# A change to a kernel

A Trainium2 kernel in Tile. Each change is traced through the code before it is run; then its result is given, and at the end why.

## The inputs

From the reference program:

~~~python
D_MODEL = 1024
BATCH = 1
SEQ = 256
DEPTH = 2
GRID_W = 64
CTX_LEN = 256
Q_BLOCK = 128
ROPE_BASE = 10000.0
EPS = 1e-6
MLA_HEADS = 8
MLA_NOPE = 64
MLA_ROPE = 32
MLA_QK = MLA_NOPE + MLA_ROPE
MLA_V = 64
MLA_Q_RANK = 384
MLA_KV_RANK = 256
GQA_HEADS = 8
GQA_KV_HEADS = 2
GQA_GROUP = GQA_HEADS // GQA_KV_HEADS
GQA_DIM = 64
FOUR_GROUPS = 4
FOUR_GROUP_DIM = 128
FOUR_WIDTH = FOUR_GROUPS * FOUR_GROUP_DIM
D_FF = 2816
CONV_W = 3
N_BRANCH = 3
KV_COLS = MLA_KV_RANK + MLA_ROPE + 2 * GQA_KV_HEADS * GQA_DIM
Q_COLS = MLA_Q_RANK + GQA_HEADS * GQA_DIM
FOUR_START = KV_COLS + Q_COLS
GATE_START = FOUR_START + FOUR_WIDTH
IN_COLS = GATE_START + N_BRANCH * D_MODEL
A_HEADS = 8
A_HEAD_DIM = 64
A_WIDTH = A_HEADS * A_HEAD_DIM
DILATED_PATTERNS = ((128, 1), (512, 4), (2048, 16))
A_HALF_STEPS = 64
A_BLOCK = 64
REL_BUCKETS = 32
REL_MAX_DISTANCE = 1024
B_HEADS = 4
B_KEY_DIM = 128
B_VAL_DIM = 256
B_K_WIDTH = B_HEADS * B_KEY_DIM
B_V_WIDTH = B_HEADS * B_VAL_DIM
CHUNK = 32
def setup_inputs(seed=0):
    out = dict(first_inputs(seed))
    for name, value in second_inputs(seed + 1).items():
        if name != "x":
            out[name + "_2"] = value
    return out
def setup_inputs(seed=0):
    import zlib
    import numpy as np
    out = dict(_drawn_inputs(seed))
    spreads = {}
    factors = {'ctx': 2.968,
     'b_mod': 3.808,
     'g_norm1': 8.0,
     'g_norm2': 6.056,
     'g_cq': 8.0,
     'g_ckv': 8.0,
     'g_qn_mla': 8.0,
     'g_kn_mla': 8.0,
     'g_qn_gqa': 8.0,
     'g_kn_gqa': 8.0,
     'conv_b': 8.0,
     'gla_gate_up_2': 2.674,
     'gla_gate_bias_2': 7.741,
     'gla_norm_2': 28.764,
     'hgrn_lower_bounds_2': 8.0,
     'hgrn_norm_2': 25.542,
     'rel_bias_2': 8.0}
    for name, (base, spread) in spreads.items():
        noise = np.random.default_rng([zlib.crc32(name.encode()), seed]).standard_normal(out[name].shape)
        drawn = base * np.exp(spread * noise) if base else spread * noise
        out[name] = __import__('jax').numpy.asarray(drawn.astype(out[name].dtype))
    for name, factor in factors.items():
        out[name] = (out[name] * factor).astype(out[name].dtype)
    return out
~~~

## The kernel

This version passes the check below. Parts that the changes do not touch are left out, as marked.

~~~python
import math
from contextlib import ExitStack
import numpy as np
import concourse.bass as bass
import concourse.tile as tile
from concourse import mybir
from concourse._compat import with_exitstack
F32 = mybir.dt.float32
F32R = mybir.dt.float32r
I32 = mybir.dt.int32
AF = mybir.ActivationFunctionType
ALU = mybir.AluOpType
# ... lines 13 to 15 left out
P = 128
D = 1024
KD = D // P
SEQ = 256
# ... lines 20 to 31 left out
def constants():
# ... lines 33 to 42 left out
    def rope(rot):
        n_f = rot // 4
        row = np.repeat(np.arange(SEQ // 64, dtype=np.float32), 64)
# ... lines 46 to 71 left out
    def __init__(self, nc, name, a, slack=0):
# ... lines 73 to 88 left out
        (a, b, _), (c, d, _) = (s.indices(n) for s, n in zip(ix, self.shape))
# ... lines 90 to 99 left out
def setup(nc, inputs):
    arrays, packs, A = {}, [], {}
    def put(name, a):
        a = np.ascontiguousarray(a)
        arrays[f"{name}_dram"] = a
        A[name] = nc.dram_tensor(f"{name}_dram", a.shape, mybir.dt.from_np(a.dtype), kind="ExternalInput").ap()
# ... lines 106 to 136 left out
def tile_kernel(ctx: ExitStack, tc: tile.TileContext, A, C, out):
    nc = tc.nc
    def pool(name, bufs=1, space=None, side=None, stack=ctx):
# ... lines 140 to 146 left out
        return stack.enter_context(tc.tile_pool(name=name, bufs=bufs, **kw))
# ... lines 148 to 155 left out
    last_ops = {}
    def psum(shape, tag="acc"):
        return ps.tile(shape, F32, tag=tag, name=tag, bufs=PBUFS[tag])
    BUFS = {"w": 8, "t": 20, "acc": 2, "wraw": 4, "wspl": 4}
    PBUFS = {"acc": 5, "tp": 2, "po": 1}
    def sc(shape, name, tag="w", bufs=None, dt=F32):
        return scr.tile(shape, dt, tag=tag, name=name, bufs=bufs or BUFS[tag])
# ... lines 163 to 172 left out
    RAW = 1024
    def wload(src):
        k, c = src.shape[0] // P, src.shape[1]
        raw = wp.tile([P, RAW], F32, tag="wraw", name="wraw", bufs=BUFS["wraw"])
        v = raw[:, : k * c].rearrange("p (k c) -> p k c", k=k)
        first = load_after.pop() if load_after else None
        with tc.issue_after(first.ins) if first else ExitStack():
            last_ops["load"] = nc.sync.dma_start(out=v, in_=src.part())
        return v
    load_after = []
    def wsplit(v, into=None):
        k, c = v.shape[1], v.shape[2]
        if into is not None:
            hi, lo = into if isinstance(into, list) else (into[:, 0], into[:, 1])
# ... lines 187 to 190 left out
        act, dve = held.pop() if held else (None, None)
        with tc.issue_after(act.ins) if act else ExitStack():
            nc.scalar.copy(out=w(hi), in_=v)
        with tc.issue_after(dve.ins) if dve else ExitStack():
# ... lines 195 to 197 left out
    def hold(n):
        held[:] = [(last_ops["act"], last_ops["dve"])] * n
    def mm3(o, lh, ll, rh, rl, first, last):
        nc.tensor.matmul(o, lh, rh, start=first, stop=False)
        nc.tensor.matmul(o, lh, rl, start=False, stop=False)
        last_ops["pe"] = nc.tensor.matmul(o, ll, rh, start=False, stop=last)
    def proj_fm_steps(w, c0, ncols, act, evict, T):
        ah, al = act
        K = w.shape[0] // P
        cr = min(512, RAW // K // P * P)
        cp = min(256, 1024 // K // P * P)
        for cb in range(0, ncols, cr):
            cw = min(cr, ncols - cb)
            raw = wload(w[:, c0 + cb : c0 + cb + cw])
            for pc in range(0, cw, cp):
                pw = min(cp, cw - pc)
                wh, wl = wsplit(raw[:, :, pc : pc + pw])
                for c in range(0, pw, P):
                    o = psum([P, 512])
                    for k in range(K):
                        mm3(o[:, :T], wh[:, k, c : c + P], wl[:, k, c : c + P], ah(k), al(k), k == 0, k == K - 1)
                    evict((cb + pc + c) // P, o[:, :T])
                    yield
    def proj_fm(*a):
        for _ in proj_fm_steps(*a):
            pass
    def fm_half(ws, act, os_, a, ks=range(KD), n=256):
        ah, al = act
        sl = slice(a, a + n)
        for o, (wh, wl) in zip(os_, ws):
            for k in ks:
                mm3(o[:, sl], wh[:, k], wl[:, k], ah(k)[:, sl], al(k)[:, sl], k == 0, k == KD - 1)
            yield
    def tm_half(ws, n, act, tts, evict, os_=None, k=0):
        ah, al = act
        os_ = os_ or [psum([P, 512]) for _ in tts]
        for wh, wl in ws:
# ... lines 235 to 239 left out
            yield
# ... lines 241 to 243 left out
    def halves_last(ws, act, evict):
        ah, al = act
        for a in (0, 256):
            ct = 0
            for wh, wl in ws():
                K, cp = wh.shape[1], wh.shape[2]
                for c in range(0, cp, P):
                    o = psum([P, 512])
# ... lines 252 to 256 left out
                    yield
    def chain(*gens):
        for g in gens:
            yield from g
    def beside(work, bg, skip=0):
        for i, _ in enumerate(work):
            if i >= skip:
                next(bg, None)
    def pipeline(units, fill=None, every=1):
        n = max(len(u) for u in units)
        for s in range(len(units) + n - 1):
# ... lines 268 to 270 left out
            if fill is not None and s % every == 0:
                next(fill, None)
    def proj_tm_steps(w, c0, widths, act, tts, evict):
        ah, al = act
        K = w.shape[0] // P
        for wi, n in enumerate(widths):
            os_ = [psum([P, 512]) for _ in tts]
            kr = min(KD, RAW // n)
            kp = min(4, 1024 // n)
            for k0 in range(0, K, kr):
                raw = wload(w[k0 * P : min(K, k0 + kr) * P, c0 : c0 + n])
                for k1 in range(0, raw.shape[1], kp):
                    kn = min(kp, raw.shape[1] - k1)
                    wh, wl = wsplit(raw[:, k1 : k1 + kn, :])
# ... lines 285 to 289 left out
                    if k0 + k1 + kn < K:
                        yield
# ... lines 292 to 294 left out
            yield
    def proj_tm(*a):
        for _ in proj_tm_steps(*a):
            pass
    def to_hilo(hi, lo, src):
        last_ops["act"] = nc.scalar.copy(out=hi, in_=src)
        last_ops["dve"] = nc.vector.tensor_tensor(out=lo, in0=src, in1=hi.bitcast(F32), op=ALU.subtract)
    def rsqrt_cols(ss, n, mul, eps, name):
# ... lines 303 to 305 left out
        last_ops["pow"] = nc.gpsimd.tensor_tensor(out=r[:, :n], in0=t[:, :n], in1=mhalf[:, :n], op=ALU.pow)
        return r[:, :n]
    def transposed(src_tiles, dst_evict, rows=P):
        o = psum([P, 512], tag="tp")
        for j, s in enumerate(src_tiles):
            last_ops["tp"] = nc.tensor.transpose(o[: s.shape[1], j * P : j * P + s.shape[0]], s, ident[: s.shape[0], : s.shape[0]])
        dst_evict(o)
# ... lines 313 to 326 left out
    pick = const1("pick", [P, 2, 32])
    nc.vector.memset(pick, 0.0)
    for v in range(2):
        nc.vector.memset(pick[:, v, v : v + 1], 1.0)
    par, rowbc = [], []
    for l in range(DEPTH):
        t = const1(f"par{l}", [P, 245])
        par.append(
            dict(bm=t[:, 0:48], g1=t[:, 48:56], g2=t[:, 56:64], gcq=t[:, 64:67], gckv=t[:, 67:69], cb=t[:, 69:113],
                 cw=t[:, 113:245].rearrange("p (j c) -> p j c", j=3), all=t)
        )
        rb = const1(f"rowbc{l}", [P, 320])
        rowbc.append(dict(qm=rb[:, 0:96], km=rb[:, 96:192], qg=rb[:, 192:256], kg=rb[:, 256:320], all=rb))
    def after(t, x):
        t = t.rearrange("p a b -> p (a b)") if len(t.shape) == 3 else t
        nc.vector.tensor_copy(out=t[:, 0:1], in_=x[: t.shape[0], 0:1])
    def load_par(l):
        small.dma_start(out=par[l]["all"], in_=A["par"][l])
        small.dma_start(out=rowbc[l]["all"], in_=A["rows"][l].partition_broadcast(P))
        for n, w in (("qm", 96), ("qg", 64)):
            nc.vector.tensor_scalar(out=rowbc[l][n], in0=rowbc[l][n], scalar1=w ** -0.5, scalar2=None, op0=ALU.mult)
    rope = const1("rope", [P, 2, 192])
    modT = [const1(f"mod{l}", [P, 48, 2]) for l in range(DEPTH)]
    class Mod:
# ... lines 351 to 357 stand in the diff
                if k == 0:
                    self.acc = [self.src.tile([P, 1024], F32, tag=f"macc{v}", name="macc", bufs=2) for v in vs]
                raw = self.src.tile([P, 2, 1024], F32, tag="mraw", name="mraw", bufs=self.bufs)
                nc.sync.dma_start(
                    out=raw, in_=A["w_mod"][l, k * P : (k + 2) * P, g * 1024 : (g + 1) * 1024].rearrange("(j p) c -> p j c", p=P)
                )
                for j in range(2):
                    for v in vs:
                        a, c = self.acc[v], cT[:, k + j, v : v + 1]
                        if k + j == 0:
                            p = nc.vector.tensor_scalar(out=a, in0=raw[:, j], scalar1=c, scalar2=None, op0=ALU.mult)
                        else:
# ... lines 370 to 390 stand in the diff
                    in0=o2[:, :256].rearrange("p (b j r) -> p b j r", b=2, j=4)[:, :, :, 0:2],
# ... lines 392 to 398 stand in the diff
            po_mod[:] = [psum([P, 512], tag="po")[:, :256]]
        (o,) = po_mod
        for k in ks:
            tag = ("whi", "wlo")[k % 2]
            raw = wp.tile([P, 1024], F32, tag=tag, name="mraw0", bufs=BUFS["wspl"])
            with tc.issue_after(last_ops["load"].ins) if "load" in last_ops else ExitStack():
                last_ops["load"] = nc.sync.dma_start(out=raw, in_=A["w_mod0"][h, k])
            for j in range(4):
                last_ops["pe"] = nc.tensor.matmul(
                    o[32 * j : 32 * j + 32, :], cT[:, k, :], raw[:, j * 256 : j * 256 + 256], start=(k == 0), stop=(k == KD - 1)
                )
        if ks[-1] < KD - 1:
            return
        t = sc([P, 512], "modrow")[:, :256]
        nc.scalar.copy(out=t, in_=o)
        def ev(o2):
# ... lines 415 to 419 left out
                    in1=par[0]["bm"][:, sl].rearrange("p (i b) -> p b i", i=2).unsqueeze(3).to_broadcast([P, 2, 2, 2]), op=ALU.add,
                )
        transposed([t[:, b * P : (b + 1) * P] for b in range(2)], ev)
    class Squares:
        def __init__(self, apart=True):
            self.acc = sc([P, 512], "nacc", tag="acc")
            self.last, self.apart = {}, apart
        def add(self, k, a, T):
            sl = slice(a, a + T)
            if k == 0:
                nc.scalar.activation(out=self.acc[:, sl], in_=X[k][:, sl], func=AF.Square)
                return
            sq = sc([P, 512], "nsq")
            nc.scalar.activation(out=sq[:, :T], in_=X[k][:, sl], func=AF.Square)
# ... lines 434 to 440 stand in the diff
                nc.tensor.matmul(o[:, i : i + 1], self.acc[:, t : t + P], ones[:, 0:1], start=True, stop=not self.apart)
                if self.apart:
                    last_ops["pe"] = nc.tensor.matmul(o[:, i : i + 1], self.last[t], ones[:, 0:1], start=False, stop=True)
    def norm_factor(acc, t0, t1, res, tag="acc", slack=0):
        nt = (t1 - t0) // P
        o = psum([P, 512], tag="po")
        acc.columns(o, t0, t1)
        r = rsqrt_cols(o[:, :nt], nt, 1.0 / D, EPS, "nr")
        dg = sc([P, 4, P], "ndiag")
        nc.vector.tensor_tensor(
            out=dg[:, :nt, :], in0=ident.unsqueeze(1).to_broadcast([P, nt, P]), in1=r.unsqueeze(2).to_broadcast([P, nt, P]), op=ALU.mult
        )
        for _ in range(1 + slack):
            yield
        rb = psum([P, 512], tag=tag)
        with tc.issue_after(last_ops["pe"].ins) if "pe" in last_ops else ExitStack():
# ... lines 457 to 463 stand in the diff
        w = 1 if a == 0 else 0
# ... lines 465 to 471 stand in the diff
        nc.vector.scalar_tensor_tensor(
            out=ab[:, kk], in0=modT[l][:, s0 + KD : s0 + 2 * KD, w][:, kk], scalar=1.0, in1=g[:, kk], op0=ALU.add, op1=ALU.mult
        )
        for k in ks:
            A_, B_ = ab[:, k : k + 1], modT[l][:, s0 + k, w : w + 1]
            t = sc([P, 512], "nt")[:, :256]
            if scaled:
                with tc.issue_after(half0.ins) if a else ExitStack():
                    nc.vector.tensor_scalar(out=t, in0=X[k][:, sl], scalar1=A_, scalar2=None, op0=ALU.mult)
            else:
                nc.vector.scalar_tensor_tensor(out=t, in0=X[k][:, sl], scalar=A_, in1=res[0][:, :256], op0=ALU.mult, op1=ALU.mult)
            last_ops["act"] = nc.scalar.activation(out=hh[:, k, sl], in_=t, func=AF.Identity, bias=B_, scale=1.0)
            last_ops["dve"] = nc.vector.scalar_tensor_tensor(out=hl[:, k, sl], in0=t, scalar=B_, in1=hh[:, k, sl].bitcast(F32), op0=ALU.add, op1=ALU.subtract)
            if k % 2:
                yield
# ... lines 487 to 495 left out
    rb = []
    for _ in norm_factor(acc0, 0, 512, rb):
        pass
    for k in range(KD):
        nc.vector.tensor_tensor(out=X[k], in0=X[k], in1=rb[0], op=ALU.mult)
# ... lines 501 to 520 left out
    norm1 = {}
    def layer(l):
        full = l == 0
        q0 = 0 if full else 256
        T = 512 - q0
        nb = 512 // T
        qtts = list(range(q0 // P, 4))
        W = {n: A[n][l] for n in ("w_in", "w_uq", "w_ukv", "w_br_mla", "w_br_gqa", "w_four", "w_o", "w_up", "w_down")}
        pr, rb = par[l], rowbc[l]
        segs = [(a, 1 if a == 0 else 0) for a in range(q0, 512, 256)]
        hh, hl = hts
        if l:
            for _ in norm1[l]:
                pass
            norm1b = norm_steps(l, 0, accs[l], 256)
        act_all = (lambda k: hh[:, k, :], lambda k: hl[:, k, :])
        act_q = (lambda k: hh[:, k, q0:], lambda k: hl[:, k, q0:])
        dr = {n: drp.tile([4 * P, 512], F32, tag=f"dr{n}", name=f"dr{n}", bufs=2) for n in ("four", "gqa", "mla")}
        xas = ExitStack()
        xap = None if full else pool("xa", stack=xas)
        att = ExitStack()
        qk = pool(f"qk{l}", stack=att, side="right")
        KTg = qk.tile([P, 512], F32, name="KTg")
        QTg = qk.tile([P, 4, T], F32, name="QTg")
        Vg = qk.tile([P, 4, 128], F32, name="Vg")
        krope = qk.tile([P, 4, 32], F32, name="krope")
# ... lines 547 to 550 left out
        cqh = pk.tile([P, 3, T], F32R, name="cqh")
        cql = pk.tile([P, 3, T], F32R, name="cql")
        def ev_rank(hi, lo, gain, ssq, n):
            def ev(ct, o):
# ... lines 555 to 566 left out
            return ev
        def rank_rstd(ssq, nt, width, name):
            o = psum([P, 512], tag="po")
# ... lines 570 to 576 left out
        def drain():
            if pend:
                pipeline(list(pend))
                pend.clear()
        def ev_kvg(tt, wi, o):
            nc.scalar.copy(out=krope[:, tt, :], in_=o[:, 0:32])
            nc.scalar.copy(out=Vg[:, tt, :], in_=o[:, 160:288])
# ... lines 584 to 586 left out
            def b():
                head_scale(k, 2, 64, r, rb["kg"])
                if tt >= 2:
                    rope_apply(k, 2, 0, 32, rope[:, tt - 2, 64:192])
            def c():
                transposed([k.rearrange("p h n -> p (h n)")], lambda o2: nc.scalar.copy(out=KTg[:, tt * P : (tt + 1) * P], in_=o2[:, :P]))
            pend.append([b, c])
        ssk = sc([P, 512], "ssk", tag="acc", bufs=2)
        slot = lambda tag, n: qk.tile([P, n, 2, 1024], F32R, tag=tag, name="wstay")
        kt_, qt_, vm_ = slot("KT", 2), slot("QT", 3 - nb), slot("Vm", 1)
        stay = [vm_[:, 0], kt_[:, 0], kt_[:, 1], qt_[:, 0], qt_[:, 1] if full else None]
        w_in = W["w_in"]
        def load_ck():
            return [wsplit(wload(w_in[:, j * P : j * P + P]), stay[3 * j] if full else None) for j in range(2)]
        w_kvg = []
        ck = [psum([P, 512]) for _ in range(2)]
        if full:
            kvg = [psum([P, 512], tag="tp" if t == 3 else "acc") for t in range(4)]
            def half(h, parts):
                w_h = []
                for a, b, into in parts:
                    load_after.append(last_ops["load"])
                    w_h.append(wsplit(wload(w_in[(4 * h + a) * P : (4 * h + b) * P, 256:544]), into))
                for a in (0, 256):
                    for _ in norm_steps(0, 0, None, a, True, range(4 * h, 4 * h + 4)):
# ... lines 612 to 617 left out
            load_after.append(last_ops["load"])
            w_ck = load_ck()
            first_mod(1, range(4, KD))
            with tc.issue_after(last_ops["pe"].ins):
                for _ in fm_half(w_ck[:1], act_all, ck[:1], 0, range(1), 512):
                    pass
            with tc.issue_after(last_ops["tp"].ins):
# ... lines 625 to 638 left out
        for ct, o in enumerate(ck):
            ev_k(ct, o)
        if not full:
            for _ in tm_half(w_kvg, 288, act_all, range(2, 4), ev_kvg):
                pass
        if full:
            xd = [A["tok"][k] for k in range(KD)]
        else:
            xd = drp.tile([P, KD, T], F32, tag="xd", name="xd")
            xd = [xd[:, k, :] for k in range(KD)]
            for k in range(KD):
                nc.scalar.dma_start(out=xd[k], in_=X[k][:, q0:])
        rkv = rank_rstd(ssk, 4, 256, "rkv")
        def ev_qg(tt, wi, o):
            q = sc([P, 512], "qraw")
            nc.scalar.copy(out=q.rearrange("p (j g n) -> p j g n", j=4, g=2), in_=o.rearrange("p (g j n) -> p j g n", j=4, g=2))
            q3 = q.rearrange("p (h n) -> p h n", h=8)
            r = head_rstd(q3, 8, 64)
            def b():
                head_scale(q3, 8, 64, r, rb["qg"])
                if tt >= 2:
                    rope_apply(q3, 8, 0, 32, rope[:, tt - 2, 64:192])
            def c():
                transposed(
                    [q[:, j * P : (j + 1) * P] for j in range(4)],
                    lambda o2: nc.vector.tensor_copy(out=QTg[:, :, tt * P - q0 : (tt + 1) * P - q0], in_=o2.rearrange("p (h t) -> p h t", h=4)),
                )
            pend.append([b, c])
        drain()
        if full:
            load_after.append(last_ops["load"])
            hold(3)
        proj_tm(W["w_in"], Q_START + 384, [512], act_all, qtts, ev_qg)
        ssq = sc([P, 512], "ssq", tag="acc", bufs=2)
        proj_fm(W["w_in"], Q_START, 384, act_q, ev_rank(cqh, cql, pr["gcq"], ssq, 384), T)
        drain()
        rq = rank_rstd(ssq, len(qtts), 384, "rq")
        dft = qk.tile([P, 3, SEQ], F32, tag="Vm", name="dft")
# ... lines 677 to 679 left out
        dhl = qk.tile([P, 2, 3, SEQ], F32R, tag="KT", name="dhl")
        dh, dl = dhl[:, 0], dhl[:, 1]
        to_hilo(dh, dl, dft)
        fhl = qk.tile([P, 2, len(qtts), 512], F32R, tag="QT", name="fhl")
        fh, fl = fhl[:, 0], fhl[:, 1]
        proj_tm(W["w_in"], FOUR_START, [512], act_q, range(len(qtts)), lambda tt, wi, o: to_hilo(fh[:, tt, :], fl[:, tt, :], o))
        def dft_unit(a):
            st = {}
            def rows(i):
                def f():
                    if not i:
                        st["z"] = [[sc([P, 4, P], "dz", dt=F32R) for _ in range(2)] for _ in range(2)]
                    o = psum([P, 512])
                    for j in range(2):
                        g = 2 * i + j
                        for t in range(2):
                            tt = (a - q0) // P + t
                            gs = slice(g * P, g * P + P)
                            mm3(o[:, j * 256 : j * 256 + 256], fh[:, tt, gs], fl[:, tt, gs], dh[:, t], dl[:, t], t == 0, t == 1)
                    for z, w in zip(st["z"], (0, 1)):
                        gs = slice(2 * i, 2 * i + 2)
                        to_hilo(z[0][:, gs], z[1][:, gs], o.rearrange("p (g w k) -> p g w k", g=2, w=2)[:, :, w])
                return f
            def columns():
                (ch, cl), (sh, sl) = st["z"]
                U, V, w = psum([P, 512]), psum([P, 512]), psum([P, 512], tag="tp")[:, 0:4]
# ... lines 706 to 711 left out
            def out():
                U, V, w = st["o"]
                u = sc([P, 512], "fu").rearrange("p (g k) -> p g k", g=4)
                nc.scalar.copy(out=u, in_=U)
                for gs in (slice(0, 2), slice(2, 4)):
                    fo = sc([P, 2, 256], "fo")
                    nc.scalar.copy(out=fo[:, :, P], in_=w[:, gs])
                    nc.scalar.copy(out=fo[:, :, 0], in_=u[:, gs, 0])
                    nc.vector.tensor_tensor(out=fo[:, :, 1:P], in0=u[:, gs, 1:P], in1=V[:, gs, 1:P], op=ALU.subtract)
                    nc.vector.tensor_tensor(out=fo[:, :, 255:P:-1], in0=u[:, gs, 1:P], in1=V[:, gs, 1:P], op=ALU.add)
                    nc.scalar.dma_start(out=dr["four"].rearrange("(g p) t -> p g t", p=P)[:, gs, a : a + 256], in_=fo)
            return [rows(0), rows(1), columns, out]
        pipeline([dft_unit(a) for a, _ in segs])
        KT = qk.tile([P, 8, 512], F32, tag="KT", name="KT")
        QT = qk.tile([P, 8, T], F32, tag="QT", name="QT")
        Vm = qk.tile([P, 4, 8, 64], F32, tag="Vm", name="Vm")
        gates = {}
        gt = [xp.tile([P, nb, T], F32, tag=f"x{k}", name=f"gt{k}") for k in range(KD)]
        for bi in range(nb):
            gates[bi] = [gt[k][:, bi, :] for k in range(KD)]
        y = gates[0]
        po_now, done = {}, []
        def gate_steps():
            for bi in gates:
                yield from proj_fm_steps(
                    W["w_in"], GATE_START + (2 - bi) * D, D, act_q, lambda ct, o: half_tanh(gates[bi][ct], o), T
                )
        def half_tanh(dst, o):
# ... lines 740 to 750 stand in the diff
                gated(gs[ct], o, gs[ct])
                yt = y[ct0 + ct]
                if bi:
                    nc.vector.tensor_tensor(out=yt, in0=yt, in1=gs[ct], op=ALU.add)
                if bi == 2:
                    to_hilo(yh[:, ct0 + ct, :], yl[:, ct0 + ct, :], yt)
            return ev
        def branch_steps(bi, n, wn):
            while n != "four" and done.count(n) < len(qtts):
                yield
            b = load_branch(bp.tile([P, 2, 4, T], F32R, name=f"b{n}"), n)
            yield from proj_fm_steps(W[wn], 0, D, b, branch_evict(bi, gates[bi]), T)
        every = 4 if full else 1
        fill = chain(gate_steps(), branch_steps(0, "four", "w_four"))
        if not full:
# ... lines 766 to 777 left out
        def ukv_unit(tt, n):
            st = []
            def a():
                if n not in ukv:
                    ukv[n] = wsplit(wload(W["w_ukv"][:, n * 512 : (n + 1) * 512]))
                o = psum([P, 512])
# ... lines 784 to 791 left out
                st.extend(latent(kr, 4, tt, rb["km"], KT[:96, n * 4 : n * 4 + 4, tt * P : (tt + 1) * P]))
            return [a, lambda: st[0](), lambda: st[1]()]
        uqw = {}
        def uq_unit(n, ti, tt):
            st = []
            def a():
                if n not in uqw:
                    uqw[n] = [wsplit(wload(W["w_uq"][a : a + b, n * 384 : (n + 1) * 384])) for a, b in ((0, 2 * P), (2 * P, P))]
                wa, wb = uqw[n]
                o = psum([P, 512])
                for k in range(3):
                    wh, wl = (wa[0][:, k], wa[1][:, k]) if k < 2 else (wb[0][:, 0], wb[1][:, 0])
                    sl = slice(tt * P - q0, (tt + 1) * P - q0)
# ... lines 805 to 808 left out
                st.extend(latent(q3, 4, tt, rb["qm"], QT[:96, n * 4 : n * 4 + 4, tt * P - q0 : (tt + 1) * P - q0]))
            return [a, lambda: st[0](), lambda: st[1]()]
        units = [ukv_unit(tt, n) for n in range(2) for tt in range(4)] + [uq_unit(n, ti, tt) for n in range(2) for ti, tt in enumerate(qtts)]
        pipeline(units, fill, every)
        prep.close()
        brn = ExitStack()
        bp = pool(f"bp{l}", stack=brn, side="right")
        def unit(name, tt, i, heads):
# ... lines 817 to 819 left out
            def a():
                st["p"] = []
                Ss = [psum([P, 512])[:, :nk] for _ in heads]
                for S, (q, k, v) in zip(Ss, heads):
                    nc.tensor.matmul(S, q, k[:, :nk], start=True, stop=True)
                for S in Ss:
# ... lines 826 to 829 left out
                    st["p"].append((p, m))
            def b():
                st["pT"] = []
                for j, (p, m) in enumerate(st["p"]):
# ... lines 834 to 836 left out
                    cp = nc.scalar.copy if j else nc.vector.tensor_copy
# ... lines 838 to 841 left out
                    st["pT"].append(pT)
            def c():
                if i == 0:
                    po_now[name] = psum([P, 512], tag="po")
                po = po_now[name]
                for kt in range(nkt):
                    for j in range(2):
                        nc.tensor.matmul(
                            po[64 * j : 64 * j + 64, i * P : (i + 1) * P], heads[j][2][:, kt, :], st["pT"][j][:, kt, :],
                            start=(kt == 0), stop=(kt == nkt - 1),
                        )
                if i == 3:
                    oT = sc([P, 512], "oT")
                    nc.scalar.copy(out=oT, in_=po)
                    done.append(name)
                    nc.scalar.dma_start(
                        out=dr[name].rearrange("(k p) t -> p k t", p=P)[:, :, tt * P : (tt + 1) * P], in_=oT.rearrange("p (k t) -> p k t", k=4)
# ... lines 859 to 861 left out
        for tt in qtts:
            ts = slice(tt * P - q0, (tt + 1) * P - q0)
            for i in range(4):
                units.append(unit("gqa", tt, i, [(QTg[gs, i, ts], KTg[gs, :], Vg[:, :, gs]) for gs in (slice(0, 64), slice(64, P))]))
        for tt in qtts:
            ts = slice(tt * P - q0, (tt + 1) * P - q0)
            for i in range(4):
                units.append(unit("mla", tt, i, [(QT[:96, h, ts], KT[:96, h, :], Vm[:, :, h, :]) for h in (2 * i, 2 * i + 1)]))
        pipeline(units, fill, every)
        for _ in fill:
            pass
        if full:
            between(gates[0][KD - 1])
        brn.close()
        if full:
            att.close()
        mg = ExitStack()
        mp = pool(f"mp{l}", stack=mg, side="right")
        yh = mp.tile([P, KD, T], F32R, name="yh")
# ... lines 881 to 888 stand in the diff
                def ev_g(ct, o):
                    gs.append(sc([P, 512], "gate")[:, :T])
                    half_tanh(gs[ct], o)
                    mod.step(ct % 2)
                def ev_b(ct, o):
                    ev_br(ct, o)
                    mod.step(ct % 2)
                proj_fm(W["w_in"], GATE_START + (2 - bi) * D + dq * 512, 512, act_q, ev_g, T)
                if not full:
                    into = [slot(("Vm", "QT")[dq], 1)[:, 0], [t[:, :, dq * P : dq * P + P] for t in hts]]
# ... lines 899 to 905 stand in the diff
            nc.scalar.dma_start(out=X[k][:, q0:], in_=xd[k])
        hgt = sc([P, KD, 2], "hgt", tag="hgt", bufs=1)
        nc.vector.tensor_scalar(out=hgt, in0=modT[l][:, 2 * KD : 3 * KD, :], scalar1=0.5, scalar2=None, op0=ALU.mult)
        def ev_res(gate, acc=None):
            def ev(ct, o, t0=q0):
                n = o.shape[1]
                for a, w in segs:
                    if t0 <= a < t0 + n:
                        nc.vector.scalar_tensor_tensor(
                            out=X[ct][:, a : a + 256], in0=o[:, a - t0 : a - t0 + 256], scalar=gate[:, ct, w : w + 1],
                            in1=X[ct][:, a : a + 256], op0=ALU.mult, op1=ALU.add,
                        )
                if acc is not None:
                    acc.add(ct, t0, n)
            return ev
        acc = Squares()
        y_act = (lambda k: yh[:, k, :], lambda k: yl[:, k, :])
        if full:
            raws = []
            free = mp.tile([P, 2, 2048], F32, tag="bhl", name="woraw")
            for i in range(4):
                raw = mp.tile([P, 2048], F32, tag="mraw", name="woraw", bufs=2) if i < 2 else free[:, i - 2, :]
                raw = raw.rearrange("p (k c) -> p k c", k=KD)
                nc.sync.dma_start(out=raw, in_=W["w_o"][:, i * 256 : i * 256 + 256].part())
                raws.append(raw)
            n2 = norm_steps(l, 1, acc, 0)
            ws = lambda: (wsplit(raw[:, :, c : c + P]) for raw in raws for c in (0, P))
            beside(halves_last(ws, y_act, ev_res(hgt, acc)), n2, KD)
        else:
            xah, xal = (xap.tile([P, KD, 258], F32R, tag=f"xa{i}", name=n) for i, n in enumerate(("xah", "xal")))
# ... lines 936 to 939 left out
            nc.scalar.copy(out=xah[:, :, 256:258], in_=b2c)
            nc.vector.tensor_tensor(out=xal[:, :, 256:258], in0=b2c, in1=xah[:, :, 256:258].bitcast(F32), op=ALU.subtract)
            res = ev_res(hgt, acc)
            def ev_xa(ct, o):
                res(ct, o)
                x = X[ct][:, q0:]
# ... lines 946 to 949 left out
            proj_fm(W["w_o"], 0, D, y_act, ev_xa, T)
            us = [psum([P, 512]) for _ in range(4)]
            rb = []
            factor = norm_factor(acc, 256, 512, rb, "tp")
            for i, (o, (wh, wl)) in enumerate(zip(us, w_up0)):
                with tc.issue_after(last_ops["pe"].ins):
# ... lines 956 to 959 left out
            nc.scalar.copy(out=rbs, in_=rb[0][:, :256])
        if full:
            for _ in n2:
                pass
        n2 = norm_steps(l, 1, acc, 256, rb=None if full else rbs)
        if full:
            ua = [[psum([P, 512]) for _ in range(2)] for _ in range(2)]
            ws = []
            for i in range(4):
                c = i // 2 * D_FF + i % 2 * P
                into = None
                if i in (1, 2):
                    into = [mp.tile([P, 1024], F32R, tag=f"macc{v}", name="wstay", bufs=2) for v in range(2)]
                elif i == 3:
                    into = mod.slot()
                ws.append(wsplit(wload(W["w_up"][:, c : c + P]), into))
# ... lines 976 to 981 left out
        mg.close()
        if not full:
            att.close()
# ... lines 985 to 989 left out
        def conv(u, m, name):
            t = sc([P, 512], name)
            nc.scalar.activation(out=t[:, :T], in_=u, func=AF.Identity, scale=pr["cw"][:, 1, m : m + 1], bias=pr["cb"][:, m : m + 1])
            t3 = t[:, :T].rearrange("p (s n) -> p s n", s=nseg)
# ... lines 994 to 1000 left out
            return t[:, :T]
        mod = Mod(up, 3, *(((0, 5), *((1, g) for g in range(6))) if full else ()))
        groups = [range(max(0, g - 2 * full), min(NFF, g + 4 - 2 * full)) for g in range(0, NFF, 4)]
        if full:
            accs[l + 1] = nacc = Squares()
        hid = {}
        def pair(m0):
            av = []
            if full and m0 == 0:
                av = [[conv(o, sel * NFF + ct, "cv") for ct, o in enumerate(ua[sel])] for sel in range(2)]
            elif m0 == 0:
                av = [[], []]
                for j, o in enumerate(us):
                    bw = sc([P, 16], "bw", tag="t")
                    nc.vector.tensor_copy(out=bw[:, 0:1], in_=o[:, 256:257])
                    u = sc([P, 512], "u")[:, :T]
                    nc.vector.tensor_tensor(out=u, in0=o[:, :256], in1=rbs, op=ALU.mult)
                    nc.scalar.activation(out=u, in_=u, func=AF.Identity, bias=bw[:, 0:1], scale=1.0)
                    av[j // 2].append(conv(u, j // 2 * NFF + j % 2, "cv"))
            else:
                for sel in range(2):
                    cs = []
                    def ev_up(ct, o):
                        cs.append(conv(o, sel * NFF + m0 + ct, "cv"))
                        mod.step(ct)
                    proj_fm(W["w_up"], sel * D_FF + m0 * P, 256, act_q, ev_up, T)
                    av.append(cs)
            for c in range(2):
                a, v = av[0][c], av[1][c]
                nc.scalar.activation(out=a, in_=a, func=AF.Silu)
                nc.vector.tensor_tensor(out=a, in0=a, in1=v, op=ALU.mult)
                xh = up.tile([P, 512], F32R, tag="xh", name="xh", bufs=10)[:, :T]
                xl = up.tile([P, 512], F32R, tag="xl", name="xl", bufs=10)[:, :T]
                to_hilo(xh, xl, a)
                hid[m0 + c] = xh, xl
        def down(grp):
# ... lines 1037 to 1044 stand in the diff
                res = ev_res(modT[l][:, 5 * KD :, :])
                def ev_down(ct, o):
                    res(ct, o)
                    mod.step(ct % 4 == 3)
                proj_fm(wd, 0, D, h_act, ev_down, T)
        todo = [m0 for grp in groups for m0 in grp[::2]]
        for grp in groups:
            while todo and todo[0] < grp[-1] + (4 if full and grp is groups[0] else 2):
                pair(todo.pop(0))
            down(grp)
        ff.close()
        xas.close()
    def rel_rows(y0):
        rel = sc([32, 8], "rel", tag="t")
# ... lines 1059 to 1063 left out
        o = psum([P, 512], tag="tp")
        nc.tensor.matmul(o[:8, :], rel, oh[:32, :], start=True, stop=True)
        r = sc([P, 512], "relrow")
        nc.scalar.copy(out=r[:8, :], in_=o[:8, :])
        for h in range(8):
            row = drp.tile([512], F32, name=f"row{h}", tag=f"row{h}")
            small.dma_start(out=row, in_=r[h : h + 1, :])
            d = drp.tile([129 * 512], F32, name=f"rel{h}", tag=f"rel{h}")
            small.dma_start(out=d[: P * 512].rearrange("(p c) -> p c", c=512), in_=row.partition_broadcast(P))
            toep.append(d)
    toep = []
    two = lambda x: x.unsqueeze(1).to_broadcast([P, 2, x.shape[1]])
    def scan_prep(sp, cmask, times_q, times_k, g, gscale, bufs):
# ... lines 1077 to 1082 left out
        res = (qe, ke, qd, kd, m2, m3)
        def steps():
            nc.vector.memset(sm[:, 2:4], 0.0)
            for d in range(2):
                nc.vector.tensor_tensor_scan(out=c[:, d], data0=cmask, data1=g[:, d], initial=0.0, op0=ALU.mult, op1=ALU.add)
                yield
# ... lines 1089 to 1104 left out
            with tc.issue_after(e.ins):
                last_ops["exp"] = nc.scalar.activation(out=sm, in_=sm, func=AF.Exp, scale=gscale)
            yield
            times_q(qe)
            yield
            times_k(ke)
            yield
            f = lambda i, d: sm[:, i, d].rearrange("p h a -> p (h a)")
            w8 = lambda x: x.rearrange("p (a j) -> p a j", j=CH)
            for d in range(2):
                for dst, src, i in ((qd, qe, 0), (kd, ke, 1)):
                    nc.vector.tensor_tensor(out=w8(dst[:, d]), in0=w8(src[:, d]), in1=f(i, d).unsqueeze(2).to_broadcast([P, 16, CH]), op=ALU.mult)
                yield
            for d in range(2):
# ... lines 1119 to 1127 left out
                yield
        return res, steps()
    def scan_scores(bmask, res, h):
        st = {}
        def a():
            X, Y = psum([P, 512]), psum([P, 512], tag="tp")
# ... lines 1134 to 1137 left out
            qe, ke, qd, kd, m2, m3 = res
# ... lines 1139 to 1153 left out
        def b():
            X, Y = st["x"]
            at = sc([P, 2, 2, P], "at")
            nc.scalar.copy(out=at.rearrange("p s w t -> p (s w t)"), in_=X)
            nc.vector.copy_predicated(at[:, :, 0, :], bmask, Y[:, 0:256].rearrange("p (s t) -> p s t", s=2))
            st["at"] = at
        def c(po, v):
            for tt in range(2):
                for s in range(2):
                    nc.tensor.matmul(po(tt), st["at"][:, s, 0 if s == tt else 1, :], v(s), start=(s == 0), stop=(s == 1))
        return a, b, c
    def head_out(po, n, V, gate, dst):
        ss = sc([P, 16], "hss", tag="t")
        for i in range(n):
            j = sc([P, 512], "sqj")
            nc.scalar.activation(out=j[:, :V], in_=po[:, i * V : (i + 1) * V], func=AF.Square, accum_out=ss[:, i : i + 1])
        r = rsqrt_cols(ss[:, :n], n, 1.0 / V, NORM_EPS, "ho")
        for i in range(n):
            s = slice(i * V, (i + 1) * V)
            nc.vector.scalar_tensor_tensor(out=dst[:, s], in0=po[:, s], scalar=r[:, i : i + 1], in1=gate[:, s], op0=ALU.mult, op1=ALU.mult)
    class OutNorm:
# ... lines 1175 to 1180 left out
        def first(self, wi, order):
            for tt in range(2):
                self.o[tt, wi] = psum([P, 512])
            for i in range(0, len(order), 2):
# ... lines 1185 to 1189 left out
                yield
        def last(self, order, dst, by_tt=False, on_pe=()):
# ... lines 1192 to 1196 left out
            with tc.issue_after(last_ops["pe"].ins):
                for tt in on_pe:
                    for wi in range(2):
                        last_ops["pe"] = nc.tensor.matmul(self.o[tt, wi], alpha, z(tt, wi), start=False, stop=False)
            for tt in range(2):
                st = sc([P, 16], "bnst", tag="t")
                for wi in range(2):
                    with tc.issue_after(last_ops["pe"].ins) if by_tt else ExitStack():
# ... lines 1205 to 1216 left out
    def ln_rows(op, bufs, i):
        gb = []
        for tag, n in (("qd", "ln_gain_2"), ("kd", "ln_bias_2")):
            t = op.tile([P, 2, 512], F32, tag=tag, name=n, bufs=bufs)
            nc.scalar.dma_start(out=t, in_=A[n][i].partition_broadcast(P).rearrange("p (w c) -> p w c", w=2))
            gb.append(t)
        return gb
    def fm_to(dst, func=AF.Copy):
        def ev(ct, o):
            with tc.issue_after(last_ops["exp"].ins) if func != AF.Copy else ExitStack():
# ... lines 1227 to 1229 left out
        for _ in range(n):
# ... lines 1231 to 1233 left out
        for _ in work:
            for _ in range(ratio):
                next(bg, None)
        for _ in bg:
            pass
    def second():
# ... lines 1240 to 1274 left out
        def gla(sub):
# ... lines 1276 to 1300 left out
            qk = chain(
# ... lines 1302 to 1304 left out
            vs = proj_tm_steps(w, 2560 + sub * 512, [512], act, range(2), lambda tt, wi, o: nc.scalar.copy(out=v[:, tt, :], in_=o))
            times_q = lambda e: nc.vector.scalar_tensor_tensor(out=e, in0=two(q), scalar=P ** -0.5, in1=e, op0=ALU.mult, op1=ALU.mult)
            times_k = lambda e: nc.vector.tensor_tensor(out=e, in0=two(k), in1=e, op=ALU.mult)
            res, prep = scan_prep(ap, cmask, times_q, times_k, g, 1.0 / 16.0, 1)
            def heads():
# ... lines 1310 to 1314 left out
                for j in range(2):
                    h = h0 + j
                    po = psum([P, 512], tag="po")
# ... lines 1318 to 1324 left out
                    ks = slice(4 + 2 * h, 6 + 2 * h)
# ... lines 1326 to 1331 left out
        def gate_b():
            for wi in range(2):
                gn = sc([P, 512], "gn")
                nc.scalar.dma_start(out=gn, in_=A["gla_norm_2"][0, wi * 512 : wi * 512 + 512].partition_broadcast(P))
                def ev(tt, _, o):
# ... lines 1337 to 1340 left out
        def dilated():
            def unit(qt, blk):
# ... lines 1343 to 1389 left out
                def c():
                    po = psum([P, 512], tag="po")
# ... lines 1392 to 1400 left out
                    ks = slice(2 * blk, 2 * blk + 2)
# ... lines 1402 to 1413 left out
        for _ in qk0:
# ... lines 1415 to 1433 left out
        def dst4(tt, o, z, mu, r):
# ... lines 1435 to 1437 left out
            for wi in range(2):
                nc.scalar.activation(out=z[wi], in_=o[wi], func=AF.Identity, scale=r, bias=nm[:, 0:1])
                def ev(o):
# ... lines 1441 to 1447 left out
                    ks = slice(4 * wi, 4 * wi + 4)
# ... lines 1449 to 1458 left out
        for _ in ln.first(1, range(4, 12)):
# ... lines 1460 to 1473 left out
        for _ in range(2):
# ... lines 1475 to 1478 left out
        for _ in v_half(1):
# ... lines 1480 to 1486 left out
        def values(grp, cols=slice(0, 512)):
# ... lines 1488 to 1490 left out
            ev = lambda tt, wi, o: nc.scalar.copy(out=v[tt][:, cols], in_=o)
# ... lines 1492 to 1512 left out
        def scan(sub, q, g, fn):
# ... lines 1514 to 1526 left out
            res, prep = scan_prep(cp, cmask, times_q, times_k, lg, 1.0, 2)
# ... lines 1528 to 1534 left out
            po = psum([P, 512], tag="po")
# ... lines 1536 to 1544 left out
            ks = slice(2 * sub, 2 * sub + 2)
# ... lines 1546 to 1621 left out
~~~

## The check

Each version is built for the chip and then run in the instruction-level simulator with its race detector on. The run must end, and the outputs must be finite and agree with the reference within bounds. A version can fail by a data race, a semaphore race, a deadlock, NaN or inf, wrong values, a read of memory that it has not written, or a refusal by the build. The simulator fills memory that was never written with NaN and refuses most reads of bytes that still belong to an earlier tile. Tile gives a tile its slot at its first write; tiles of one tag take their slots in the order in which the code first writes them, while other ready work may be reordered; a deadlock over slots is found when the kernel is built. The race detector takes semaphore waits and drains, with what follows from them, as order. Queue order serves between TensorE's matmuls and transposes, except in the row-tile case below; on another engine it does not order a compute instruction's write after an earlier compute instruction's read, whatever the distance. It also counts as data races, when nothing orders them, two engines on one PSUM bank and 32-partition quadrant, reads included; two matmuls from different row tiles of one tiling mode into one bank and quadrant; and two Pool instructions in which different Q7 cores both read or both write the same 16 partitions, the cores being counted from each operand's start partition. A wait on an engine's compute instruction covers its earlier compute instructions. Most reads of SBUF or PSUM bytes last written under another tensor's name are refused, padding included.

## Change 1, to the kernel above

~~~diff
--- before.py
+++ after.py
@@ -351,7 +351,11 @@
         def __init__(self, src, bufs, *parts):
             self.acc, self.src, self.bufs = None, src, bufs
             self.todo = [(l, g, k) for l, g in parts for k in range(0, KD, 2)]
+            self.tail = []
         def step(self, n=1):
+            if self.tail:
+                with tc.issue_after(last_ops["pe"].ins):
+                    self.tail.pop(0)()
             for _ in range(min(n, len(self.todo))):
                 l, g, k = self.todo.pop(0)
                 vs = range(1 if l and g > 1 else 2)
@@ -370,21 +374,23 @@
                             p = nc.vector.scalar_tensor_tensor(out=a, in0=raw[:, j], scalar=c, in1=a, op0=ALU.mult, op1=ALU.add)
                         tc.keep_in_program_order(p)
                 if k == KD - 2:
-                    o = psum([P, 512], tag="po")[:, :256]
-                    for v in vs:
-                        for j in range(4):
-                            nc.tensor.matmul(
-                                o[32 * j : 32 * j + 32, :], pick[:, v], self.acc[v][:, j * 256 : (j + 1) * 256], start=(v == 0), stop=(v == vs[-1])
-                            )
-                    self.o = o
-                    self.close(l, g)
+                    self.tail = list(self.ends(l, g, vs, self.acc))
         def finish(self):
-            self.step(len(self.todo))
+            while self.todo or self.tail:
+                self.step()
         def slot(self):
             return self.src.tile([P, 2, 1024], F32R, tag="mraw", name="wstay", bufs=self.bufs)
-        def close(self, l, g):
-            t = sc([P, 512], "modrow")[:, :256]
-            nc.scalar.copy(out=t, in_=self.o)
+        def ends(self, l, g, vs, acc):
+            t = []
+            def row():
+                o = psum([P, 512], tag="po")[:, :256]
+                for v in vs:
+                    for j in range(4):
+                        last_ops["pe"] = nc.tensor.matmul(
+                            o[32 * j : 32 * j + 32, :], pick[:, v], acc[v][:, j * 256 : (j + 1) * 256], start=(v == 0), stop=(v == vs[-1])
+                        )
+                t.append(sc([P, 512], "modrow")[:, :256])
+                nc.scalar.copy(out=t[0], in_=o)
             def ev(o2):
                 nc.vector.tensor_tensor(
                     out=modT[l][:, 8 * g : 8 * g + 8, :].rearrange("p (j b) w -> p b j w", j=4),
@@ -392,7 +398,7 @@
                     in1=par[l]["bm"][:, 8 * g : 8 * g + 8].rearrange("p (j b) -> p b j", j=4).unsqueeze(3).to_broadcast([P, 2, 4, 2]),
                     op=ALU.add,
                 )
-            transposed([t[:, b * P : (b + 1) * P] for b in range(2)], ev)
+            return row, lambda: transposed([t[0][:, b * P : (b + 1) * P] for b in range(2)], ev)
     po_mod = []
     def first_mod(h, ks=range(KD)):
         if ks[0] == 0:
@@ -434,7 +440,7 @@
             if k == KD - 1 and self.apart:
                 self.last.update({a + t: sq[:, t : t + P] for t in range(0, T, P)})
             else:
-                eng = nc.gpsimd if T == 256 else nc.vector
+                eng = nc.gpsimd if T == 256 and k < KD - 2 else nc.vector
                 eng.tensor_tensor(out=self.acc[:, sl], in0=self.acc[:, sl], in1=sq[:, :T], op=ALU.add)
         def columns(self, o, t0, t1):
             for i, t in enumerate(range(t0, t1, P)):
@@ -457,7 +463,7 @@
             last_ops["pe"] = nc.tensor.matmul(rb[:, : t1 - t0], ones, dg[:, :nt, :].rearrange("p a b -> p (a b)"), start=True, stop=True)
         res.append(rb)
         yield
-    def norm_steps(l, which, acc, a, scaled=False, ks=range(KD), rb=None):
+    def norm_steps(l, which, acc, a, scaled=False, ks=range(KD), rb=None, slack=None):
         g = par[l]["g1" if which == 0 else "g2"]
         s0 = 3 * KD * which
         hh, hl = hts
@@ -465,7 +471,7 @@
         sl = slice(a, a + 256)
         res = [] if rb is None else [rb]
         if not scaled and rb is None:
-            yield from norm_factor(acc, a, a + 256, res, slack=int(a == 0))
+            yield from norm_factor(acc, a, a + 256, res, slack=int(a == 0) if slack is None else slack)
         half0 = last_ops.get("dve")
         ab = sc([P, KD], "ab", tag="ab", bufs=2)
         kk = slice(ks[0], ks[-1] + 1)
@@ -740,11 +746,15 @@
             nc.scalar.activation(out=dst, in_=o, func=AF.Tanh, scale=0.5)
         def gated(dst, o, gate):
             nc.vector.scalar_tensor_tensor(out=dst, in0=gate, scalar=1.0, in1=o, op0=ALU.add, op1=ALU.mult)
-        def load_branch(bhl, n):
+        def branch_raws(n):
+            raws = []
             for k in range(4):
-                raw = sc([P, 512], "braw")
-                nc.scalar.dma_start(out=raw[:, :T], in_=dr[n][k * P : (k + 1) * P, q0:512])
-                to_hilo(bhl[:, 0, k, :], bhl[:, 1, k, :], raw[:, :T])
+                raws.append(sc([P, 512], "braw")[:, :T])
+                nc.scalar.dma_start(out=raws[k], in_=dr[n][k * P : (k + 1) * P, q0:512])
+            return raws
+        def load_branch(bhl, n, raws=None):
+            for k, raw in enumerate(raws or branch_raws(n)):
+                to_hilo(bhl[:, 0, k, :], bhl[:, 1, k, :], raw)
             return lambda k: bhl[:, 0, k, :], lambda k: bhl[:, 1, k, :]
         def branch_evict(bi, gs, ct0=0):
             def ev(ct, o):
@@ -881,8 +891,9 @@
         yl = mp.tile([P, KD, T], F32R, name="yl")
         mod = Mod(mp, 2, *(((0, 2), (0, 3), (0, 4)) if full else ()))
         w_up0 = []
+        raws = None
         for bi, n, wn in ((1, "gqa", "w_br_gqa"), (2, "mla", "w_br_mla"))[nb - 1 :]:
-            b = load_branch((mp if full else qk).tile([P, 2, 4, T], F32R, tag="bhl" if full else "KT", name="bhl"), n)
+            b = load_branch((mp if full else qk).tile([P, 2, 4, T], F32R, tag="bhl" if full else "KT", name="bhl"), n, raws)
             for dq in range(2):
                 gs = []
                 ev_br = branch_evict(bi, gs, dq * 4)
@@ -899,7 +910,9 @@
                     raw = xap.tile([P, KD, 256], F32, tag=f"xa{dq}", name="upraw")
                     nc.sync.dma_start(out=raw, in_=W["w_up"][:, dq * D_FF : dq * D_FF + 256].part())
                     w_up0 += [wsplit(raw[:, :, c * P : c * P + P], into[c]) for c in range(2)]
-                proj_fm(W[wn], dq * 512, 512, b, ev_b, T)
+                for i, _ in enumerate(proj_fm_steps(W[wn], dq * 512, 512, b, ev_b, T)):
+                    if bi < 2 and dq and i == 2:
+                        raws = branch_raws("mla")
         mod.finish()
         x_tiles(T if full else 512)
         for k in range(KD):
@@ -1037,8 +1050,9 @@
             h_act = (lambda k: hid[grp[k]][0], lambda k: hid[grp[k]][1])
             wd = W["w_down"][grp[0] * P : (grp[-1] + 1) * P, :]
             if full and grp is groups[-1]:
-                norm1[l + 1] = norm_steps(l + 1, 0, nacc, 0)
+                norm1[l + 1] = norm_steps(l + 1, 0, nacc, 0, slack=2)
                 assert not mod.todo
+                mod.finish()
                 ws = [wsplit(wload(wd[:, c : c + 256]), mod.slot() if c else None) for c in range(0, D, 256)]
                 beside(halves_last(lambda: ws, h_act, ev_res(modT[l][:, 5 * KD :, :], nacc)), norm1[l + 1], KD)
             else:
~~~

### Trace

1. Hunks in diff order, no judgement.
   - `Mod.__init__` adds `self.tail`; `step` pops one tail entry first, under `issue_after(last_ops["pe"].ins)`.
   - At `k == KD - 2` the matmuls and `close` become `self.tail = list(self.ends(...))`. `finish` loops over todo and tail. `ends` returns `row` (PSUM tag `po`, a `modrow` tile of tag `w`) and a transpose closure (tag `tp`) that writes `modT[l][:, 8g:8g+8]`.
   - `Squares.add` moves k = 6 (and k = 7 when not apart) from Pool to VectorE.
   - `norm_steps` gets a `slack` argument.
   - `load_branch` is split; `branch_raws` writes four `braw` tiles (tag `w`) by DMA before any `to_hilo`.
   - In the merge the "mla" raws are loaded after the third step of the gqa projection, `dq == 1`.
   - `down`: `slack=2`, and `mod.finish()` after the assert.

2. Lifetime of `self.acc`. `self.tail = list(self.ends(l, g, vs, self.acc))` passes the list itself. The next group rebinds `self.acc` at k == 0, but `ends` keeps the old list, and `row` is popped at the head of the next `step`, before that rebinding. With `bufs=2` on `macc0` and `macc1` the old tiles are read before the new ones are written. Closed.

3. PSUM `po`, one slot. `row` takes it, writes it and copies it out to `modrow` within one closure, so nothing is held between steps. The four column tiles write partitions 32j to 32j+31 of one bank, each in its own quadrant, with `start=(v == 0)` per quadrant. The Trainium skill's PSUM page gives the zero region as bank times written quadrants, so j = 1 does not clear j = 0. Closed.

4. Tag `w`, eight slots. Can four raws at once starve the tag? In the merge at i == 2, gates 0 to 2 of this dq have been read, so gate 3, perhaps one `modrow`, and four raws make 6. The `to_hilo` calls that free the raws follow step 3, which does not need them. For "four" in the attention fill, the printed stages keep two p and two pT tiles between steps; if all are of tag `w`, 4 + 4 = 8, which fits. The allocation lines of p and pT are left out. No cycle is shown.

5. The early "mla" raws. They read `dr["mla"]`, whose last write is the `oT` DMA of the attention pipeline, finished in program order before the merge. `raws` stays None for layer 1, since `[nb - 1 :]` with nb = 2 leaves only bi = 2. In layer 0 bi = 1 sets it at dq = 1 and bi = 2 consumes it. Closed.

6. `Squares` on VectorE. `self.acc[:, sl]` is read and written in place, `sq` is in SBUF, and both engines may do `tensor_tensor` there; Tile's dependency tracking orders Pool's k = 5 before VectorE's k = 6. Closed.

7. Merge Mod: parts (0,2), (0,3), (0,4), with `mod.finish()` before `hgt` reads `modT[l][:, 2 * KD : 3 * KD, :]`. `finish` now runs until todo and tail are both empty, so group 4's row and transpose are traced. Closed.

8. Feed-forward Mod, layer 0: parts (0,5), then (1,0) to (1,5). Question: is group 5, columns 40 to 47 of `modT[0]`, written before `down` reads it through `ev_res(modT[l][:, 5 * KD :, :])`?
   - Groups: NFF = 22; g = 0 gives `range(0, 2)`. The loop bound is `grp[-1] + 4` = 5, so pairs 0, 2 and 4 run before `down(groups[0])`; pair 6 does not.
   - Pair 0 with `full` uses `ua` and calls no `mod.step`.
   - Pair 2 has two sels with ct = 0, 1: `step(0)`, `step(1)`, `step(0)`, `step(1)`. This does two work items, k = 0 and k = 2.
   - Pair 4 does the same: k = 4, then k = 6 at its very last call. In that call the tail check comes first and the tail is empty; afterwards `if k == KD - 2` fills it with two closures. No call follows in the pair.
   - Before the change, that same last call issued the matmuls and `close`, so columns 40 to 47 were written just in time.

9. The first `down`, after the change. It is not the last group, so it takes the else branch, which has no `finish`. For ct = 0, `res(ct, o)` reads `gate[:, 0, w]`, column 40, for both segments. Only then does `mod.step(ct % 4 == 3)`, a `step(False)`, pop `row`. For ct = 1, `res` reads column 41, and only then is the transpose closure popped, whose `ev` writes columns 40 to 47. From ct = 2 on, the reads come after the write.

10. Could an earlier writer supply columns 40 and 41? The printed Mods of layer 0 write groups 2, 3 and 4 in the merge; `first_mod` is called before with h = 1 and serves the early part. Group 5 is listed only in this Mod. The tile comes from `const1(f"mod{l}", [P, 48, 2])`, and no printed line clears it. Tile orders accesses as traced, so the later write waits for these reads instead of feeding them; dependency tracking does not mend a read traced too early.

11. What the read gives. `modT[0]` is one persistent tile, already live through its other columns, so these bytes belong to it and hold the fill for unwritten memory, NaN. `scalar_tensor_tensor` multiplies `o` by the NaN scalar and adds X, so `X[0]` and `X[1]` become NaN over both 256-column segments. `Squares` and layer 1's norm spread it to every feature.

12. The last `down` of layer 0: `assert not mod.todo`, then `mod.finish()` flushes the last tail before `norm1` is advanced. That end is sound; only the first `down` comes too soon.

13. Weighing. The raws' slot count is tight but shows no cycle, and the PSUM and buffer moves close. The early read of columns 40 and 41 follows from program order on every schedule. The forecast is failure by NaN entering the residual in layer 0's first `down`; a report of it as an unwritten read is the nearest alternative.

Verdict before the run: it produces NaN or inf (chance of passing: 4 in 100).

### Result

The version read memory that it had not written, or went out of bounds.

~~~text
RuntimeError: Attempt to read data for sbuf tensor mod0_108 (id: 27) accessed memory that's uninitialized
~~~

## Trying a fix

Steps 8 and 9 found it: `mod0_108` is `modT[0]`, and its unwritten bytes are columns 40 and 41. A repair must empty `mod.tail` before the first `down` reads the gate; doing that only for `groups[0]` keeps every other tail spread over the steps.

~~~diff
--- before.py
+++ after.py
@@ -1057,4 +1057,6 @@
                 beside(halves_last(lambda: ws, h_act, ev_res(modT[l][:, 5 * KD :, :], nacc)), norm1[l + 1], KD)
             else:
+                while grp is groups[0] and mod.tail:
+                    mod.step(0)
                 res = ev_res(modT[l][:, 5 * KD :, :])
                 def ev_down(ct, o):
~~~

`step(0)` pops one closure and takes no work item, so two rounds trace `row` and the transpose before any `res`, and columns 40 to 47 are written first. Only one `modrow` tile, `po` and one `tp` slot are taken, with no conv tile of the pairs still awaiting a read. The count of work items stays, so `assert not mod.todo` still holds. What remains is a race or a wrong value that the early stop hid. Chance of passing: 88 in 100.

The patched version passed the check.

The pass confirms the order for group 5; the patched version was not run on a chip. The patch cures the fault but gives up spreading this tail: `row` and the transpose run back to back. "its unwritten bytes are columns 40 and 41" is too narrow: columns 40 to 47 were all still unwritten.

## Why change 1 failed

The rule comes from the message: a VectorE read of SBUF bytes that nothing has written is refused. In the passing kernel, `step` at `k == KD - 2` called `close` at once, so the last call of pair 4 had traced the write of group 5 before the first `down` began.

A chip would be harmed too (not run): by the code the gate is read before it is computed, so two feature blocks would be scaled by whatever lay there.

The trace in hindsight. The cause was right, but the predicted outcome was not: the check refused the read, and no NaN was reported. Steps 8 and 9 decided it.

Step 11 did not come about: "`X[0]` and `X[1]` become NaN" and "spread it to every feature". The run ended at the unwritten read, before any spread. Step 13 repeats this with "failure by NaN entering the residual", though it names the unwritten read as the alternative.

Step 12 is wrong in saying that `mod.finish()` "flushes the last tail". The 28 work items end at the last `mod.step` of the fifth `down`, and the first two calls in pair 20 empty that tail, so `finish` finds nothing left in the last `down`. Its conclusion, that this end is sound, still holds.

Step 10 rested on the unseen body of `const1`; the message names only the tile, but it shows that bytes of it were unwritten at a read, so nothing had cleared it whole. Step 4 rested on left-out `p` and `pT` lines; the patched version keeps the earlier raws and passes, which bears out that no slot cycle arises but not the count of eight.

To carry over. When a result's last write is deferred to later calls of a stepping routine, count the calls left before its first reader, and check whether that reader comes before or after the step in the same callback.
